# A change to a kernel

A Trainium2 kernel in Tile. Each change is traced through the code before it is run; then its result is given, and at the end why.

## The inputs

From the reference program:

~~~python
D_MODEL = 2048
BATCH = 1
SEQ = 512
DEPTH = 2
EPS = 1e-6
Q_BLOCK = 128
NEG_INF = -1e30
FORCE = 1e9
NSA_HEADS = 16
NSA_GROUPS = 2
NSA_HPG = NSA_HEADS // NSA_GROUPS
NSA_DK = 64
NSA_DV = 64
NSA_CMP_HID = 64
CMP_LEN = 32
CMP_STRIDE = 16
SLC_LEN = 64
SLC_TOPK = 16
WINDOW = 512
MLA_HEADS = 8
Q_LORA = 512
KV_LORA = 512
QK_NOPE = 128
QK_ROPE = 64
V_HEAD = 128
ROPE_THETA = 10000.0
RWKV_HEAD = 64
RWKV_HEADS = D_MODEL // RWKV_HEAD
DECAY_LORA = 96
A_LORA = 96
LNX_EPS = 64e-5
NSA_Q_W = NSA_HEADS * NSA_DK
NSA_KV_W = 6 * NSA_GROUPS * NSA_DK
NSA_G_W = 3 * NSA_HEADS
NSA_Z_W = NSA_HEADS * NSA_DV
MLA_QA_W = Q_LORA
MLA_KVA_W = KV_LORA + QK_ROPE
MLA_Z_W = MLA_HEADS * V_HEAD
IN0_SIZES = (NSA_Q_W, NSA_KV_W, NSA_G_W, NSA_Z_W, MLA_QA_W, MLA_KVA_W, MLA_Z_W)
IN0_W = NSA_Q_W + NSA_KV_W + NSA_G_W + NSA_Z_W + MLA_QA_W + MLA_KVA_W + MLA_Z_W
MIX0_W = NSA_HEADS * NSA_DV + MLA_HEADS * V_HEAD
kernel_name = "nsa_mla_rwkv7_adaln_hybrid"
~~~

The reference program's inputs, by name, type and shape:

~~~text
x: float32 [1, 512, 2048]
c: float32 [1, 2048]
norm_g: float32 [2, 2048]
ada_w: float32 [2, 2048, 6144]
ada_b: float32 [2, 6144]
final_g: float32 [2048]
a_w_in: float32 [1, 2048, 4976]
a_w_out: float32 [1, 2048, 2048]
nsa_pe_k: float32 [1, 32, 64]
nsa_w1_k: float32 [1, 32, 64, 64]
nsa_b1_k: float32 [1, 64]
nsa_w2_k: float32 [1, 64, 64]
nsa_pe_v: float32 [1, 32, 64]
nsa_w1_v: float32 [1, 32, 64, 64]
nsa_b1_v: float32 [1, 64]
nsa_w2_v: float32 [1, 64, 64]
mla_qa_g: float32 [1, 512]
mla_w_qb: float32 [1, 512, 1536]
mla_kva_g: float32 [1, 512]
mla_w_kvb: float32 [1, 512, 2048]
r_mu: float32 [1, 6, 2048]
r_w_r: float32 [1, 2048, 2048]
r_w_k: float32 [1, 2048, 2048]
r_w_v: float32 [1, 2048, 2048]
r_w_z: float32 [1, 2048, 2048]
r_w_o: float32 [1, 2048, 2048]
r_w0: float32 [1, 2048]
r_w1: float32 [1, 2048, 96]
r_w2: float32 [1, 96, 2048]
r_a0: float32 [1, 2048]
r_a1: float32 [1, 2048, 96]
r_a2: float32 [1, 96, 2048]
r_k_k: float32 [1, 2048]
r_k_a: float32 [1, 2048]
r_r_k: float32 [1, 2048]
r_lnx_g: float32 [1, 2048]
r_lnx_b: float32 [1, 2048]
~~~

## The kernel

This version passes the check below. Parts that the changes do not touch are left out, as marked.

~~~python
import math
from contextlib import ExitStack
import concourse.bass as bass
import concourse.tile as tile
from concourse import mybir
from concourse._compat import with_exitstack
F32 = mybir.dt.float32
R32 = mybir.dt.float32r
BF16 = mybir.dt.bfloat16
AF = mybir.ActivationFunctionType
ALU = mybir.AluOpType
AX = mybir.AxisListType
PSUM = bass.MemoryType.PSUM
DRAM = bass.MemoryType.DRAM
P = 128
D = 2048
S = 512
KT = D // P
EPS = 1e-6
NEG = -1e30
VEC = {}
_n = 0
# ... lines 23 to 27 left out
NVEC = _n
C_ID, C_ONE, C_BD, C_CEN = 0, 128, 256, 384
NCA = 512
A_DIST, A_CMP, A_ROW = 0, 512, 640
NC0 = 644
M_MM, M_CQ, M_SQ, M_CK, M_SK = 0, 512, 1024, 1536, 2048
NCM = 2560
B_GM, B_AM, B_SCAN = 0, 128, 192
NC1 = 704
@with_exitstack
def _trunk(ctx, tc, d, out, stop=None):
    nc = tc.nc
    def pool(**k):
        return tc.tile_pool(reuse_waits="tile", **k)
    cp = ctx.enter_context(pool(name="cp", bufs=1))
    dr = ctx.enter_context(tc.tile_pool(name="dr", bufs=1, space=DRAM))
    vec = cp.tile([P, NVEC], F32, name="vec")
    nc.sync.dma_start(vec, d["vec"])
    ca = cp.tile([P, C_BD], F32, name="ca")
    nc.sync.dma_start(ca, d["ca"][:, :C_BD])
    ident, ones = ca[:, C_ID:C_ID + P], ca[:, C_ONE:C_ONE + P]
    bdr = cp.tile([P, 2 * P], R32, name="bdr")
    with pool(name="cin", bufs=1) as cin:
        bdt = cin.tile([P, 2 * P], F32, name="bdt")
# ... lines 52 to 54 left out
    epst = cp.tile([P, 2], F32, name="epst")
    nc.vector.memset(epst[:, 0:1], EPS)
    nc.vector.memset(epst[:, 1:2], 64e-5)
    zero = cp.tile([P, 1], F32, name="zero")
    nc.vector.memset(zero, 0.0)
    mod = cp.tile([P, 2, 48], F32, name="mod")
    gs = cp.tile([P, 2, KT], F32, name="gs")
    def v_(name, i=0, n=1):
        o = VEC[name] + i
        return vec[:, o:o + n]
    def f32(ap):
        return ap.bitcast(F32)
    def split(hi, lo, src):
        nc.scalar.activation(hi, src, AF.Copy)
        nc.vector.tensor_tensor(lo, src, f32(hi), op=ALU.subtract)
    wraw = ctx.enter_context(pool(name="wraw", bufs=2))
    whl = ctx.enter_context(pool(name="whl", bufs=3))
    wcount = [0]
    def uid():
        wcount[0] += 1
        return wcount[0]
    def wload(src, kt, f, whole=0):
        u = uid()
        raw = wraw.tile([P, 1024], F32, tag="raw", name=f"raw{u}")
        hi = whl.tile([P, 1024], R32, tag="wh", name=f"wh{u}")
        lo = whl.tile([P, 1024], R32, tag="wl", name=f"wl{u}")
        n = kt * f
        nc.sync.dma_start(raw[:, :n], src)
        split(hi[:, whole:n], lo[:, whole:n], raw[:, whole:n])
        if whole:
            return hi, lo, raw
        v = lambda t: t[:, :n].rearrange("p (k f) -> p k f", f=f)
        return v(hi), v(lo)
    def bdmm(ps, mat, hi, lo):
        nc.tensor.matmul(ps, mat, hi, start=True, stop=False)
        nc.tensor.matmul(ps, mat, lo, start=False, stop=True)
    def mm3(ps, ah, al, bh, bl, start, stop_):
        nc.tensor.matmul(ps, ah, bh, start=start, stop=False)
        nc.tensor.matmul(ps, al, bh, start=False, stop=False)
        nc.tensor.matmul(ps, ah, bl, start=False, stop=stop_)
    def project(ps, src, xh, xl, kts=KT, f=P):
        step = max(1, 1024 // f)
        for k0 in range(0, kts, step):
            n = min(step, kts - k0)
            wh, wl = wload(src[:, k0 * f:(k0 + n) * f], n, f)
            for k in range(n):
                kk = k0 + k
                mm3(ps, wh[:, k, :], wl[:, k, :], xh[kk], xl[kk], kk == 0, kk == kts - 1)
    class Tiles:
        def __init__(self, src, xh, xl, ps, n=2, total=KT, first=True):
            self.a, self.ps, self.n, self.total, self.first, self.done = (src, xh, xl), ps, n, total, first, {}
        def __getitem__(self, p):
            src, xh, xl = self.a
            if p not in self.done:
                lead = p == 0 and self.first or p == self.total - self.n
                js = range(p, p + self.n) if lead else [p]
                pss = [self.ps(j) for j in js]
                for k0 in range(0, KT, 8):
# ... lines 113 to 117 left out
                self.done.update(zip(js, pss))
            return self.done.pop(p)
    class Ada:
        def __init__(self, bufs, n=1024, i0=0, i1=D, where=None):
            self.stack = ExitStack()
            self.n, self.i0, self.i1 = n, i0, i1
            self.pool = where or self.stack.enter_context(pool(name=f"ada{uid()}", bufs=bufs, side="right"))
            self.bufs = bufs
            self.sc = self.pool.tile([P, i1 - i0], F32, tag="adac", name=f"sc{uid()}", bufs=1)
            nc.sync.dma_start(self.sc, d["c"][i0:i1].partition_broadcast(P))
            for o in range(0, i1 - i0, n):
                hs = self.sc[:, o:o + n]
                th = self.tile()
                nc.scalar.activation(th, hs, AF.Tanh, scale=0.5)
                nc.vector.scalar_tensor_tensor(hs, th, 1.0, hs, op0=ALU.add, op1=ALU.mult)
        def tile(self):
            return self.pool.tile([P, self.n], F32, tag="adaw", name=f"adaw{uid()}", bufs=self.bufs)
        def col(self, layer, j):
            m = mod[:, layer, j:j + 1]
            for i in range(self.i0, self.i1, self.n):
                w = self.tile()
                nc.sync.dma_start(w, d["ada"][layer, j][:, i:i + self.n])
                nc.vector.tensor_tensor_reduce(w, w, self.sc[:, i - self.i0:i - self.i0 + self.n], 0.5,
                                               v_("ada_b", layer * 48 + j) if i == 0 else m,
                                               op0=ALU.mult, op1=ALU.add, accum_out=m)
        def scale_shift(self, layer, kt):
            self.col(layer, kt)
            self.col(layer, KT + kt)
            gain(layer, kt)
    def gain(layer, kt):
        nc.vector.scalar_tensor_tensor(gs[:, layer, kt:kt + 1], mod[:, layer, KT + kt:KT + kt + 1], 1.0,
                                       v_("norm_g", layer * KT + kt), op0=ALU.add, op1=ALU.mult)
    def rstd_of(pool, ps, n, eps, name):
        rs = pool.tile([P, S], F32, tag="rsr", bufs=1, name=f"rs_{name}")
        nc.scalar.activation(rs, ps, AF.Sqrt, bias=eps, scale=1.0 / n)
        nc.vector.reciprocal(rs, rs)
        return rs
    x1d = dr.tile([KT, P, S], F32, name="x1d")
    yd = dr.tile([KT, P, S], F32, name="yd")
    latd = dr.tile([8, P, S], F32, name="latd")
    szd = dr.tile([8, P, S], F32, name="szd")
    rsd = dr.tile([2, P, S], F32, name="rsd")
    kped = dr.tile([P, S], F32, name="kped")
    H = ExitStack()
    c0p = H.enter_context(pool(name="c0p", bufs=1, side="right"))
    c0 = c0p.tile([P, NC0], F32, name="c0")
    hp = H.enter_context(pool(name="hp", bufs=1, side="right"))
    hh = [hp.tile([P, S], R32, name=f"hh{k}") for k in range(KT)]
    hl = [hp.tile([P, S], R32, name=f"hl{k}") for k in range(KT)]
    ssl = [hp.tile([P, S], F32, name=f"ssl{i}") for i in range(2)]
    ada = Ada(6)
    with ExitStack() as st0:
        xp = st0.enter_context(pool(name="xp", bufs=1))
        tp = st0.enter_context(pool(name="tp", bufs=2))
        xt = [xp.tile([P, S], F32, name=f"xt{k}") for k in range(KT)]
        for k in range(KT):
            nc.sync.dma_start(xt[k], d["x"][k])
        with pool(name="pss0", bufs=1, space=PSUM) as pss:
            ss = pss.tile([P, S], F32, name="ss0")
            for k in range(KT):
                sq = tp.tile([P, S], F32, tag="t", name=f"sq{k}")
                nc.scalar.activation(sq, xt[k], AF.Square)
                nc.tensor.matmul(ss, ones, sq, start=k == 0, stop=k == KT - 1)
            rs = rstd_of(tp, ss, D, epst[:, 0:1], "x0")
        psk = st0.enter_context(pool(name="psk", bufs=1, space=PSUM))
        acc = [psk.tile([P, S], F32, name=f"acc{j}") for j in range(8)]
        for k in range(KT):
            ada.scale_shift(0, k)
            t = tp.tile([P, S], F32, tag="t", name=f"t{k}")
            nc.gpsimd.tensor_tensor(t, xt[k], rs, op=ALU.mult)
            h = tp.tile([P, S], F32, tag="h", name=f"h{k}")
            nc.scalar.activation(h, t, AF.Identity, bias=mod[:, 0, k:k + 1], scale=gs[:, 0, k:k + 1])
            split(hh[k], hl[k], h)
            wh, wl = wload(d["win_a"][k], 1, 1024)
# ... lines 192 to 195 left out
        for j in range(8):
            t = tp.tile([P, S], F32, tag="t", name=f"lt{j}")
            if j % 2:
                nc.vector.tensor_copy(t, acc[j])
            else:
                nc.scalar.activation(t, acc[j], AF.Copy)
            nc.sync.dma_start(latd[j], t)
            sq = tp.tile([P, S], F32, tag="h", name=f"sql{j}") if j % 4 else ssl[j // 4]
            nc.scalar.activation(sq, t, AF.Square)
            if j % 4:
                nc.vector.tensor_tensor(ssl[j // 4], ssl[j // 4], sq, op=ALU.add)
    ada.stack.close()
    with ExitStack() as L0:
        pp = L0.enter_context(pool(name="pp", bufs=2, space=PSUM))
# ... lines 210 to 213 left out
        PIECES = (([(0, 0, 2), (1, 1, 1)],), ([(0, 2, 2), (1, 2, 2)], [(2, 2, 2), (3, 3, 1)]))
        def scores_exp(ps, bias, n, scale, pt, sums):
            mn = at.tile([P, 1], F32, tag="mn", name=f"mn{uid()}", bufs=6)
            nc.vector.tensor_tensor_reduce(pt, ps, bias, -scale, 3e38, op0=ALU.add, op1=ALU.min, accum_out=mn)
            nc.scalar.activation(pt, pt, AF.Exp, bias=mn, scale=-1.0, accum_out=sums)
        def pv(o, piece, blocks, vh, vl, first, last, nm):
            ncol = sum(n for _, _, n in piece) * P
            pt = ppt.tile([P, S], F32, tag="pt", name=f"pt_{nm}")
# ... lines 222 to 226 left out
            th = at.tile([P, S], R32, tag="pth", bufs=3, name=f"pth_{nm}")
            tl = at.tile([P, S], R32, tag="ptl", bufs=3, name=f"ptl_{nm}")
# ... lines 229 to 239 left out
        with ExitStack() as ns:
            n1 = ns.enter_context(pool(name="n1", bufs=1))
            V = [n1.tile([P, 4, 2, 2, 64], R32, name=f"V{i}") for i in range(2)]
            gt = n1.tile([P, 4, 48], F32, name="gt")
            vc_h = n1.tile([P, 2, P], R32, name="vc_h")
            KC = 32 + 1024
            Kh = [n1.tile([P, KC], R32, name=f"Kh{g}") for g in range(2)]
            Kl = [n1.tile([P, KC], R32, name=f"Kl{g}") for g in range(2)]
            with pool(name="n3", bufs=1) as n3:
                for tb2 in range(2):
                    pst = [pp.tile([P, S], F32, tag="pj", name=f"pst{tb2}{u}") for u in range(2)]
# ... lines 251 to 266 left out
                for i in range(2):
                    ps = pp.tile([P, S], F32, tag="pj", name=f"ps_k{i}")
                    project(ps, d["win_b"][11 + i], hh, hl)
                    pk = ps.rearrange("p (j t) -> p j t", t=P)
                    for g in range(2):
# ... lines 272 to 275 left out
                        nc.scalar.activation(kv(Kh[g])[og], pk[gr], AF.Copy)
                        nc.vector.tensor_tensor(kv(Kl[g])[gr], pk[gr], f32(kv(Kh[g]))[gr], op=ALU.subtract)
                        nc.vector.tensor_tensor(kv(Kl[g])[og], pk[gr], f32(kv(Kh[g]))[gr], op=ALU.subtract)
                w2 = n3.tile([P, 2, 64], F32, name="w2")
                nc.sync.dma_start(w2, d["cw2"])
                pe = n3.tile([P, 2, 32], F32, name="pe")
                nc.sync.dma_start(pe, d["cpe"])
                for i in range(2):
                    ps = pp.tile([P, S], F32, tag="pj", name=f"ps_c{i}")
                    project(ps, d["win_b"][9 + i], hh, hl)
                    raw = n3.tile([P, S], F32, tag="craw", name=f"craw{i}")
                    nc.scalar.activation(raw, ps, AF.Copy)
                    w1 = n3.tile([P, 32, 64], F32, tag="cw1", name=f"cw1{i}")
                    nc.sync.dma_start(w1, d["cw1"][i])
                    im = n3.tile([P, 32, 31], F32, tag="cim", name=f"cim{i}")
                    rv = raw.rearrange("p (m b) -> p b m", b=16)
                    for a in range(2):
                        nc.vector.tensor_tensor(im[:, 16 * a:16 * a + 16], rv[:, :, a:a + 31],
                                                pe[:, i, 16 * a:16 * a + 16][:, :, None].to_broadcast([P, 16, 31]), op=ALU.add)
                    hid = n3.tile([P, 31], F32, tag="chid", name=f"chid{i}")
                    tnh = n3.tile([P, 31], F32, tag="ctnh", name=f"ctnh{i}")
                    ph = psc.tile([P, S], F32, tag="sc", name=f"ph{i}")
                    for l in range(32):
                        for g in range(2):
                            gr = slice(64 * g, 64 * g + 64)
                            nc.tensor.matmul(ph[gr, :31], w1[gr, l], im[gr, l], start=l == 0, stop=l == 31)
                    nc.scalar.activation(hid, ph[:, :31], AF.Identity, bias=v_("b1_k" if i == 0 else "b1_v"))
                    nc.scalar.activation(tnh, hid, AF.Tanh, scale=0.5)
                    nc.vector.scalar_tensor_tensor(hid, tnh, 1.0, hid, op0=ALU.add, op1=ALU.mult)
                    nc.vector.tensor_scalar(hid, hid, 0.5, None, op0=ALU.mult)
                    pc = psc.tile([P, S], F32, tag="sc", name=f"pc{i}")
                    if i == 0:
# ... lines 308 to 310 left out
                        for g in range(2):
# ... lines 312 to 316 left out
                            nc.scalar.activation(Kh[g][og, :31], pc[gr, :31], AF.Copy)
                            nc.vector.tensor_tensor(Kl[g][gr, :31], pc[gr, :31], f32(Kh[g])[gr, :31], op=ALU.subtract)
                            nc.vector.tensor_tensor(Kl[g][og, :31], pc[gr, :31], f32(Kh[g])[gr, :31], op=ALU.subtract)
                    else:
                        pc2 = psc.tile([P, S], F32, tag="sc", name="pc2")
                        pcg = (pc, pc2)
                        for g in range(2):
                            gr = slice(64 * g, 64 * g + 64)
                            nc.tensor.matmul(pcg[g][:31, :64], hid[gr], w2[gr, 1], start=True, stop=True)
                        nc.vector.tensor_copy(vc_h[:96], zero[:96, :, None].to_broadcast([96, 2, P]))
                        for g in range(2):
                            nc.scalar.activation(vc_h[0:31, g, :64], pcg[g][:31, :64], AF.Copy)
                            nc.scalar.activation(vc_h[64:95, g, :64], pcg[g][:31, :64], AF.Copy)
                            nc.vector.tensor_tensor(vc_h[32:63, g, :64], pcg[g][:31, :64], f32(vc_h)[0:31, g, :64], op=ALU.subtract)
            n2 = ns.enter_context(pool(name="n2", bufs=1))
            def nsa_proj(hpair):
                g = hpair // 4
                ps = pp.tile([P, S], F32, tag="pj", name=f"ps_q{hpair}")
                project(ps, d["win_b"][13 + hpair], hh, hl)
                qs_ = []
                for u in range(2):
                    gr = slice(64 * u, 64 * u + 64)
                    og = slice(64 - 64 * u, 128 - 64 * u)
                    q = n2.tile([P, S], R32, tag=f"qst{u}", name=f"qst{hpair}{u}", bufs=2)
                    nc.scalar.activation(q[gr], ps[gr], AF.Copy)
                    nc.vector.tensor_tensor(q[og], ps[gr], f32(q)[gr], op=ALU.subtract)
                    qs_.append(q)
                ps = pp.tile([P, S], F32, tag="pj", name=f"ps_nz{hpair}")
                project(ps, d["win_b"][21 + hpair], hh, hl)
                tz = n2.tile([P, S], F32, tag="tz", name=f"tz{hpair}")
                nc.scalar.activation(tz, ps, AF.Tanh, scale=0.5)
                szs = []
                for u in range(2):
                    gr = slice(64 * u, 64 * u + 64)
                    sz = n2.tile([64, S], F32, tag=f"nsz{u}", bufs=2, name=f"nsz{hpair}{u}")
                    nc.vector.scalar_tensor_tensor(sz, tz[gr], 1.0, ps[gr], op0=ALU.add, op1=ALU.mult)
                    szs.append(sz)
                return qs_, szs
            def nsa_attn(hpair, qs_, szs):
                g = hpair // 4
                y = at.tile([P, S], F32, tag="y", bufs=1, name=f"yn{hpair}")
                for u in range(2):
# ... lines 359 to 362 left out
                    bias = n2.tile([P, S + P], F32, tag="bias", name=f"bias{head}", bufs=2)
                    nc.gpsimd.tensor_scalar(bias, c0[:, A_DIST:A_DIST + S + P], slope, 1.0, op0=ALU.mult, op1=ALU.mult)
                    o = po.tile([P, S], F32, tag="o", name=f"o{nm}")
                    pc = psc.tile([P, S], F32, tag="sc", name=f"sc_c{nm}")
# ... lines 367 to 370 left out
                    cs = at.tile([P, 4, 32], F32, tag="cs", name=f"cs{nm}")
                    cm = at.tile([P, 4, 4], F32, tag="cm", name=f"cm{nm}")
                    nc.vector.tensor_tensor(cs.rearrange("p b n -> p (b n)"), pc[:, :P], bias[:, S:], op=ALU.add)
                    nc.vector.tensor_reduce(cm[:, 0], cs, axis=AX.X, op=ALU.max)
                    nc.vector.tensor_tensor(cs, cs, cm[:, 0][:, :, None].to_broadcast([P, 4, 32]), op=ALU.subtract)
                    nc.scalar.activation(cs, cs, AF.Exp, scale=0.125)
                    nc.vector.tensor_reduce(cm[:, 1], cs, axis=AX.X, op=ALU.add)
                    nc.vector.reciprocal(cm[:, 2], cm[:, 1])
                    nc.vector.tensor_tensor(cm[:, 3], cm[:, 2], gt[:, :, 3 * head], op=ALU.mult)
                    pcm = at.tile([P, 4, 3, 32], F32, tag="pcm", bufs=1, name=f"pcm{nm}")
                    for r in range(3):
                        nc.gpsimd.tensor_tensor(pcm[:, :, r], cs, cm[:, 3][:, :, None].to_broadcast([P, 4, 32]), op=ALU.mult)
                    ptc = ppt.tile([P, S], F32, tag="pt", name=f"ptc{nm}")
                    for qb in range(4):
                        nc.tensor.transpose(ptc[:96, qb * P:(qb + 1) * P], pcm[:, qb].rearrange("p r n -> p (r n)"), ident)
                    pch = at.tile([96, S], R32, tag="pch", bufs=1, name=f"pch{nm}")
                    nc.scalar.activation(pch, ptc[:96], AF.Copy)
                    nc.vector.tensor_tensor(pch[64:96], ptc[64:96], f32(pch)[64:96], op=ALU.subtract)
                    nc.tensor.matmul(o, vc_h[:96, g], pch, start=True, stop=False)
                    for qbp in range(2):
                        sums = at.tile([P, 4], F32, tag="sums4", name=f"sums{nm}{qbp}", bufs=4)
                        pb = {}
                        for i in range(2):
# ... lines 394 to 396 left out
                            for b in range(2):
                                ps = psc.tile([P, S], F32, tag="sc", name=f"sc{nm}{qb}{b}")
# ... lines 399 to 401 left out
                                pt = at.tile([P, S], F32, tag="p", name=f"p{nm}{qb}{b}", bufs=8)
                                scores_exp(ps[:, :n], bias[:, S - n:S], n, 0.125, pt[:, :n], sums[:, 2 * i + b:2 * i + b + 1])
                                pb[i, b] = pt
                        rec = at.tile([P, 2, 2], F32, tag="rec4", name=f"rec{nm}{qbp}", bufs=4)
                        nc.vector.reciprocal(rec.rearrange("p i b -> p (i b)"), sums)
                        nc.vector.tensor_tensor(rec, rec, gt[:, 2 * qbp:2 * qbp + 2, 3 * head + 1:3 * head + 3], op=ALU.mult)
                        for b in range(2):
# ... lines 409 to 412 left out
                            for ip, piece in enumerate(PIECES[qbp]):
                                pv(o, piece, lambda j, q_: pb[q_ % 2, b][:, j * P:(j + 1) * P],
                                   lambda j: V[b][:, j, g].rearrange("p a d -> p (a d)"), None,
                                   False, qbp == 1 and b == 1 and ip == 1, f"{nm}{qbp}{b}{ip}")
                    ol = at.tile([64, S], F32, tag="ol", name=f"ol{nm}", bufs=1)
                    nc.scalar.activation(ol, o[64:], AF.Copy)
                    nc.vector.tensor_tensor(ol, o[:64], ol, op=ALU.add)
                    nc.vector.tensor_tensor(y[64 * u:64 * u + 64], ol, szs[u], op=ALU.mult)
                nc.sync.dma_start(yd[hpair], y)
            def gate_mla(head):
                if head == 8:
                    ps = pp.tile([P, S], F32, tag="pj", name="ps_kpe")
                    project(ps, d["win_b"][0], hh, hl)
                    kpe = n2.tile([P, S], F32, tag="sz", bufs=2, name="kpe")
                    nc.scalar.activation(kpe, ps, AF.Copy)
                    nc.sync.dma_start(kped, kpe)
                    return
                ps = pp.tile([P, S], F32, tag="pj", name=f"ps_z{head}")
                project(ps, d["win_b"][1 + head], hh, hl)
                sz = n2.tile([P, S], F32, tag="sz", bufs=2, name=f"sz{head}")
                nc.scalar.activation(sz, ps, AF.Tanh, scale=0.5)
                nc.vector.scalar_tensor_tensor(sz, sz, 1.0, ps, op0=ALU.add, op1=ALU.mult)
                nc.sync.dma_start(szd[head], sz)
            SCHED = ((8, 0, 1), (2,), (3,), (4,), (5,), (6,), (7,), ())
            pend = nsa_proj(0)
            for i in range(2):
                ss = po.tile([P, S], F32, tag="o", name=f"ssl{i}")
                nc.tensor.matmul(ss, ones, ssl[i], start=True, stop=True)
                nc.sync.dma_start(rsd[i], rstd_of(n2, ss, 512, epst[:, 0:1], f"l{i}"))
            for hpair in range(8):
# ... lines 443 to 446 left out
                if hpair % 4 == 0:
                    ad1 = Ada(2, 512, 256 * hpair, 256 * hpair + 1024, where=n2)
                for j in range(8 * (hpair % 4), 8 * (hpair % 4) + 8):
                    ad1.col(1, j)
                for head in SCHED[hpair]:
                    gate_mla(head)
        H.close()
        ada = Ada(3)
        NH = ExitStack()
        nhp = NH.enter_context(pool(name="nhp", bufs=1, side="right"))
        nh = [nhp.tile([P, S], R32, name=f"nh{j}") for j in range(8)]
        nl = [nhp.tile([P, S], R32, name=f"nl{j}") for j in range(8)]
        for i in (1, 0):
            rs = nhp.tile([P, S], F32, tag="rsl", name=f"rsl{i}")
            nc.sync.dma_start(rs, rsd[i])
            for j in range(4 * i, 4 * i + 4):
                lt = nhp.tile([P, S], F32, tag="lat", name=f"lat{j}", bufs=3)
                nc.sync.dma_start(lt, latd[j])
                nc.vector.scalar_tensor_tensor(lt, lt, v_(("qa_g", "kva_g")[i], j % 4), rs, op0=ALU.mult, op1=ALU.mult)
                split(nh[j], nl[j], lt)
        with ExitStack() as ml:
            m1 = ml.enter_context(pool(name="m1", bufs=1))
            m2 = ml.enter_context(pool(name="m2", bufs=1))
            cm_ = m1.tile([P, NCM], F32, name="cm_")
            nc.sync.dma_start(cm_, d["cm"])
            ps = at.tile([P, S], F32, tag="p", bufs=8, name="kpe_in")
            nc.sync.dma_start(ps, kped)
            kr = at.tile([P, S], F32, tag="p", bufs=8, name="kr")
            kr2 = at.tile([P, S], F32, tag="p", bufs=8, name="kr2")
            nc.vector.tensor_tensor(kr[:64], ps[:64], cm_[:64, M_CK:M_CK + S], op=ALU.mult)
            nc.vector.tensor_tensor(kr2[:64], ps[64:], cm_[64:, M_SK:M_SK + S], op=ALU.mult)
            nc.vector.tensor_tensor(kr[:64], kr[:64], kr2[:64], op=ALU.add)
            krh = [m1.tile([P, S], R32, name=f"krh{i}") for i in range(2)]
            krl = [m1.tile([P, S], R32, name=f"krl{i}") for i in range(2)]
            for i in range(2):
                nc.vector.tensor_copy(krh[i], zero.to_broadcast([P, S]))
                nc.vector.tensor_copy(krl[i], zero.to_broadcast([P, S]))
                for s_ in range(2):
# ... lines 485 to 487 left out
                    full = at.tile([P, S], F32, tag="p", bufs=8, name=f"kfull{i}{s_}")
                    nc.scalar.activation(full[o:o + 32], src, AF.Copy)
                    nc.vector.tensor_tensor(krl[i][o:o + 32], full[o:o + 32], f32(krh[i])[o:o + 32], op=ALU.subtract)
            scale = 192 ** -0.5
            def pair(hpair):
                wh, wl = wload(d["wkvb_v"][hpair], 4, 256)
                vh = m2.tile([P, 4, 256], R32, tag="vh", bufs=2, name=f"vh{hpair}")
                vl = m2.tile([P, 4, 256], R32, tag="vl", bufs=2, name=f"vl{hpair}")
                for tb in range(0, 4, 2):
                    ps = pp.tile([P, S], F32, tag="pj", name=f"ps_v{hpair}{tb}")
# ... lines 498 to 504 left out
                ps = pp.tile([P, S], F32, tag="pj", name=f"ps_qr{hpair}")
                project(ps, d["wqb"][8 + hpair], nh, nl, kts=4)
                t1 = m2.tile([P, S], F32, tag="qr1", name=f"qr1{hpair}")
                t2 = m2.tile([P, S], F32, tag="qr2", name=f"qr2{hpair}")
                nc.vector.tensor_tensor(t1, ps, cm_[:, M_CQ:M_CQ + S], op=ALU.mult)
                nc.vector.tensor_tensor(t2[:64], ps[64:], cm_[64:, M_SQ:M_SQ + S], op=ALU.mult)
                nc.vector.tensor_tensor(t2[64:], ps[:64], cm_[:64, M_SQ:M_SQ + S], op=ALU.mult)
                nc.vector.tensor_tensor(t1, t1, t2, op=ALU.add)
                qrh = m2.tile([P, S], R32, tag="qrh", bufs=2, name=f"qrh{hpair}")
                qrl = m2.tile([P, S], R32, tag="qrl", bufs=2, name=f"qrl{hpair}")
                split(qrh, qrl, t1)
                return vh, vl, qrh, qrl
            def proj(head):
                nm = f"m{head}"
                qk = []
                for w_, xs, c_ in (("q", 0, "wqb"), ("k", 4, "wkvb_k")):
                    ps = pp.tile([P, S], F32, tag="pj", name=f"ps_{w_}{nm}")
                    project(ps, d[c_][head], nh[xs:xs + 4], nl[xs:xs + 4], kts=4)
                    a = m2.tile([P, S], R32, tag=f"{w_}h", name=f"{w_}h{nm}", bufs=3)
                    b = m2.tile([P, S], R32, tag=f"{w_}l", name=f"{w_}l{nm}", bufs=3)
                    split(a, b, ps)
                    qk.append((a, b))
                sz = m2.tile([P, S], F32, tag="sz", name=f"sz{nm}", bufs=2)
                nc.sync.dma_start(sz, szd[head])
                return qk, sz
            def attend(head, vh, vl, qrh, qrl, qk, sz):
                u, nm = head % 2, f"m{head}"
                (qh, ql), (kh, kl) = qk
                o = po.tile([P, S], F32, tag="o", name=f"o{nm}")
                first = True
                for qbp in range(2):
                    sums = at.tile([P, 2], F32, tag="sums", name=f"sums{nm}{qbp}", bufs=4)
                    pb = []
                    for i in range(2):
# ... lines 539 to 541 left out
                        ps = psc.tile([P, S], F32, tag="sc", name=f"sc{nm}{qb}")
                        mm3(ps[:, :n], qh[:, qs], ql[:, qs], kh[:, :n], kl[:, :n], True, False)
                        mm3(ps[:, :n], qrh[:, qs], qrl[:, qs], krh[u][:, :n], krl[u][:, :n], False, True)
                        pt = at.tile([P, S], F32, tag="p", name=f"p{nm}{qb}", bufs=8)
# ... lines 546 to 548 left out
                    rec = at.tile([P, 2], F32, tag="rec", name=f"rec{nm}{qbp}", bufs=4)
# ... lines 550 to 559 left out
                y = at.tile([P, S], F32, tag="y", bufs=1, name=f"y{nm}")
                nc.vector.tensor_tensor(y, o, sz, op=ALU.mult)
                nc.sync.dma_start(yd[8 + head], y)
                for k in range(2):
                    ada.col(0, 2 * KT + 2 * head + k)
            nxt = pair(0), [proj(0)]
            for hp in range(4):
# ... lines 567 to 571 left out
                while run:
                    run = [g for g in run if next(g, 0) is None]
        NH.close()
    X1 = ExitStack()
    x1p = X1.enter_context(pool(name="x1p", bufs=1, side="right"))
    x1 = [x1p.tile([P, S], F32, name=f"x1_{k}") for k in range(KT)]
    with ExitStack() as so:
        yp = so.enter_context(pool(name="yp", bufs=1))
        y2 = so.enter_context(pool(name="y2", bufs=3))
        pw = so.enter_context(pool(name="pw", bufs=4, space=PSUM))
        ssq = x1p.tile([P, S], F32, name="ssq")
        yh, yl = [], []
        for k in range(KT):
            t = y2.tile([P, S], F32, tag="yl_", name=f"yld{k}")
            nc.sync.dma_start(t, yd[k])
            a = yp.tile([P, S], R32, name=f"yh{k}")
            b = yp.tile([P, S], R32, name=f"yl{k}")
# ... lines 589 to 591 left out
        ot_ = Tiles(d["wout"], yh, yl, lambda j: pw.tile([P, S], F32, tag="pw", name=f"pw{j}"))
        for j in range(KT):
            xr = y2.tile([P, S], F32, tag="xr", name=f"xr{j}")
            nc.sync.dma_start(xr, d["x"][j])
            ps = ot_[j]
            nc.vector.scalar_tensor_tensor(x1[j], ps, mod[:, 0, 2 * KT + j:2 * KT + j + 1], xr, op0=ALU.mult, op1=ALU.add)
            nc.sync.dma_start(x1d[j], x1[j])
            sq = y2.tile([P, S], F32, tag="sq", name=f"sq1_{j}")
            nc.scalar.activation(sq if j else ssq, x1[j], AF.Square)
            if j:
                (nc.gpsimd if j < KT - 1 else nc.vector).tensor_tensor(ssq, ssq, sq, op=ALU.add)
            gain(1, j)
    if stop == "x1":
        for k in range(KT):
            nc.sync.dma_start(out[k], x1[k])
        X1.close()
        ada.stack.close()
        return
    CE = math.exp(-0.5)
    NP, NC_, C = KT, 8, 64
    scr = lambda n, *shape: dr.tile(list(shape), F32, name=n)
# ... lines 613 to 618 left out
    unu, unt = scr("unu", 4, P, 1024), scr("unt", 4, 64, 1024)
    c1p = ctx.enter_context(pool(name="c1p", bufs=1))
    c1 = c1p.tile([P, NC1], F32, name="c1")
    nc.sync.dma_start(c1, d["c1"])
    gm, am, smask = c1[:, B_GM:B_GM + P], c1[:, B_AM:B_AM + C], c1[:, B_SCAN:B_SCAN + S]
    omu = c1p.tile([P, 96], F32, name="omu")
    nc.vector.tensor_scalar(omu, v_("mu", 0, 96), -1.0, 1.0, op0=ALU.mult, op1=ALU.add)
    nw0 = c1p.tile([P, 32], F32, name="nw0")
    nc.vector.tensor_scalar(nw0, v_("w0", 0, 32), -1.0, None, op0=ALU.mult)
    oka = c1p.tile([P, 16], F32, name="oka")
    nc.vector.tensor_scalar(oka, v_("k_a", 0, 16), -1.0, 1.0, op0=ALU.mult, op1=ALU.add)
    dm = c1p.tile([P, NP, NC_], F32, name="dm")
    xv = ctx.enter_context(pool(name="xv", bufs=16))
    bp = ctx.enter_context(pool(name="bp2", bufs=2))
    def mix(i, k, h, eng, hi=None, lo=None):
        t = bp.tile([P, S], F32, tag="mx", name=f"mx{i}_{k}")
        m = i * KT + k
        if eng == "pool":
            nc.gpsimd.tensor_scalar(t, h[:, 1:], omu[:, m:m + 1], 1.0, op0=ALU.mult, op1=ALU.mult)
        else:
            nc.scalar.activation(t, h[:, 1:], AF.Identity, scale=omu[:, m:m + 1])
        nc.vector.scalar_tensor_tensor(t, h[:, :S], v_("mu", m), t, op0=ALU.mult, op1=ALU.add)
        if hi is not None:
            split(hi, lo, t)
        return t
    def sigmoid(t):
        nc.scalar.activation(t, t, AF.Ln, bias=1.0)
        nc.scalar.activation(t, t, AF.Exp, scale=-1.0)
    def xtile(n):
        return (xv.tile([P, S], R32, tag="xh", name=f"xh{n}"), xv.tile([P, S], R32, tag="xl", name=f"xl{n}"))
    def htile(n):
        h = bp.tile([P, S + 1], F32, tag="hin", name=f"hin{n}")
        nc.vector.memset(h[:, 0:1], 0.0)
        return h
    def version(i):
        his, los = [], []
        for k in range(KT):
            hi, lo = xtile(f"{i}_{k}")
            h = htile(f"{i}_{k}")
            nc.sync.dma_start(h[:, 1:], hd[k])
            mix(i, k, h, "act", hi, lo)
            his.append(hi)
            los.append(lo)
        return his, los
    with ExitStack() as kp:
        lp = kp.enter_context(pool(name="lp", bufs=1))
# ... lines 665 to 668 left out
        pss = pa.tile([P, S], F32, tag="pa", name="pss1")
        nc.tensor.matmul(pss, ones, ssq, start=True, stop=True)
        rs = rstd_of(bp, pss, D, epst[:, 0:1], "x1")
        plo = [pl.tile([P, S], F32, tag="pl", name=f"ps_lora{i}") for i in range(2)]
        acck = [pj.tile([P, S], F32, tag="pj", name=f"ps_k1_{j}") for j in range(2)]
        acck += [pi.tile([P, S], F32, tag="pi", name=f"ps_k1_{j}") for j in (2, 3)]
        xk = ([], [])
        with pool(name="sp", bufs=2) as sp:
            for k in range(KT):
                h = sp.tile([P, S + 1], F32, tag="h", name=f"hn{k}", bufs=3)
                nc.gpsimd.memset(h[:, 0:1], 0.0)
                t = sp.tile([P, S], F32, tag="t", name=f"t1_{k}")
                nc.gpsimd.tensor_tensor(t, x1[k], rs, op=ALU.mult)
                nc.scalar.activation(h[:, 1:], t, AF.Identity, bias=mod[:, 1, k:k + 1], scale=gs[:, 1, k:k + 1])
                nc.sync.dma_start(hd[k], h[:, 1:])
                nc.gpsimd.tensor_tensor(t, h[:, :S], h[:, 1:], op=ALU.subtract)
                mix1 = lambda i: (sp.tile([P, S], F32, tag="m", name=f"m{i}_{k}", bufs=3), v_("mu", i * KT + k))
                wh, wl, raw = wload(d["win_k"][k], 1, 704, whole=192)
                hi, lo = xtile(f"2_{k}")
                x, mu = mix1(2)
                nc.vector.scalar_tensor_tensor(x, t, mu, h[:, 1:], op0=ALU.mult, op1=ALU.add)
                split(hi, lo, x)
                xk[0].append(hi)
# ... lines 692 to 695 left out
                for i, o in ((1, 0), (4, 96)):
                    x, mu = mix1(i)
                    nc.vector.scalar_tensor_tensor(x, t, mu, h[:, 1:], op0=ALU.mult, op1=ALU.add)
                    nc.tensor.matmul(plo[o // 96][:96], raw[:, o:o + 96], x, start=k == 0, stop=k == KT - 1)
        X1.close()
        ada.stack.close()
        lora = []
        for i in range(2):
            t = lp.tile([96, S], F32, tag="lt", name=f"lt{i}")
            nc.scalar.activation(t, plo[i][:96], AF.Copy if i else AF.Tanh)
            hi = lp.tile([96, S], R32, name=f"lh{i}")
            lo = lp.tile([96, S], R32, name=f"ll{i}")
# ... lines 708 to 711 left out
        u4 = lp.tile([P, 4, NC_, C], F32, name="u4")
        nc.gpsimd.memset(u4, 0.0)
        def blocks(g, h, b, b2):
            o = 64 * h + 32 * b
            return atd[g, o:o + 32, :, :, 32 * b2:32 * b2 + 32].rearrange("s r c t -> s (r c) t")
        def inverse(g):
            U = kw.tile([P, 32, 32], F32, tag="U", name=f"U{g}", bufs=1)
# ... lines 719 to 723 left out
            tmp = kw.tile([P, 16 * 16], F32, tag="Ut", name=f"Ut{g}", bufs=1)
            for s_ in range(1, 31):
                n = 31 - s_
                tv = tmp[:, :s_ * n].rearrange("p (a b) -> p a b", b=n)
                nc.gpsimd.tensor_tensor(tv, U[:, :s_, s_:s_ + 1].to_broadcast([P, s_, n]),
                                        U[:, s_:s_ + 1, s_ + 1:].to_broadcast([P, s_, n]), op=ALU.mult)
                nc.gpsimd.tensor_tensor(U[:, :s_, s_ + 1:], U[:, :s_, s_ + 1:], tv, op=ALU.add)
            return U
        def store(g, U):
            T = kw.tile([64, 32, 32], F32, tag="v1", name=f"T{g}", bufs=1)
            nc.gpsimd.tensor_copy(T, U[:64].rearrange("p s t -> p t s"))
            nc.gpsimd.dma_start(unu[g], U.rearrange("p s t -> p (s t)"))
            nc.gpsimd.dma_start(unt[g], T.rearrange("p s t -> p (s t)"))
        def inverse2(g):
            t11, t12, v1 = (kw.tile([P, 32, 32], F32, tag=n, name=f"inv2{n}_{g}", bufs=1) for n in ("t11", "t12", "v1"))
# ... lines 739 to 747 left out
            for h in range(2):
                lo, hi = slice(64 * h, 64 * h + 32), slice(64 * h + 32, 64 * h + 64)
                for q in range(2):
                    qs = slice(16 * q, 16 * q + 16)
                    pv1 = pi.tile([P, 16, 32], F32, tag="pi", name=f"pv1_{g}{h}{q}")
# ... lines 753 to 755 left out
                for q in range(2):
                    qs = slice(16 * q, 16 * q + 16)
                    pu = pi.tile([P, 16, 32], F32, tag="pi", name=f"pu_{g}{h}{q}")
# ... lines 759 to 762 left out
        kt = Tiles(d["rwk"], *xk, lambda p: pj.tile([P, S], F32, tag="pj", name=f"ps_k1_{p + 4}"), total=NP - 4, first=False)
        l2 = []
        T_ = lambda n, p, shape=(P, S), **k: kw.tile(list(shape), F32, tag=n, name=f"{n}{p}", **k)
        c3 = lambda ap: ap.rearrange("p (c t) -> p c t", t=C)
        def keys(p):
            vp = lambda n: v_(n, p)
            if p % 2 == 0:
                l2.clear()
                for n_ in ("rw2", "ra2"):
                    raw = lp.tile([96, 256], F32, tag="l2raw", name=f"l2raw{n_}{p}")
                    nc.sync.dma_start(raw, d[n_][:, p * P:(p + 2) * P])
                    hi = lp.tile([96, 256], R32, tag=f"l2h{n_}", name=f"l2h{n_}{p}")
                    lo = lp.tile([96, 256], R32, tag=f"l2l{n_}", name=f"l2l{n_}{p}")
                    split(hi, lo, raw)
                    l2.append((hi, lo))
            ps = acck[p] if p < 4 else kt[p - 4]
            cs = slice((p % 2) * P, (p % 2 + 1) * P)
            pu_ = []
            for i in range(2):
                u = pl.tile([P, S], F32, tag="pl", name=f"pl{p}{i}")
# ... lines 783 to 787 left out
            L = th
            nc.vector.tensor_tensor_scan(L, smask, th, 0.0, op0=ALU.mult, op1=ALU.add)
            ep = T_("ep", p, (P, NC_, C + 1))
            nc.vector.memset(ep[:, :, 0:1], 1.0)
# ... lines 792 to 801 left out
            nc.scalar.activation(kk, ps, AF.Identity, scale=vp("k_k"))
            sq = T_("sq", p)
            nc.scalar.activation(sq, kk, AF.Square)
            sqh, sql = (kw.tile([P, S], R32, tag=f"sq{i}", name=f"sq{i}_{p}", bufs=1) for i in range(2))
            split(sqh, sql, sq)
            km = T_("km", p)
            nc.scalar.activation(km, ta, AF.Identity, bias=oka[:, p:p + 1], scale=vp("k_a"))
            nc.vector.tensor_tensor(km, ps, km, op=ALU.mult)
            return ep, em, ta, kk, sq, sqh, sql, km
        def chunks(p, ep, em, ta, kk, sq, sqh, sql, km):
            pn = pa.tile([P, S], F32, tag="pa", name=f"pn{p}")
            bdmm(pn, bdr, sqh, sql)
            nc.vector.tensor_scalar(sq, pn, 1e-24, None, op0=ALU.max)
            nc.scalar.activation(sq, sq, AF.Ln)
            nc.scalar.activation(sq, sq, AF.Exp, scale=-0.5)
            nc.vector.tensor_tensor(kk, kk, sq, op=ALU.mult)
            bk = T_("bk", p, (P, NC_, 2, C), bufs=1)
            bh = bk[:, :, 0]
# ... lines 820 to 826 left out
            pn = pa.tile([P, S], F32, tag="pa", name=f"pat{p}")
# ... lines 828 to 832 left out
            at_ = T_("at", p, (P, NC_, C), bufs=1)
            nc.vector.tensor_tensor(at_, pn.rearrange("p (c t) -> p c t", t=C), am[:, None, :].to_broadcast([P, NC_, C]), op=ALU.mult)
            nc.sync.dma_start(atd[p // 4, :, p % 4], at_)
        nxt = keys(0)
        for p in range(NP):
# ... lines 838 to 841 left out
            if p % 4 == 3:
                if p > 4:
                    store(p // 4 - 1, U)
                U = inverse(p // 4)
# ... lines 846 to 848 left out
        vt_ = Tiles(d["rwv"], *xv_, lambda p: pj.tile([P, S], F32, tag="pj", name=f"ps_v1_{p}"))
        for p in range(NP):
            ps = vt_[p]
            vf = kw.tile([P, S], F32, tag="th", name=f"vf{p}")
            nc.scalar.activation(vf, ps, AF.Copy)
            nc.sync.dma_start(vfd[p], vf)
            pt = pl.tile([P, S], F32, tag="pl", name=f"pvt{p}")
            for b in range(4):
                nc.tensor.transpose(pt[:, b * P:(b + 1) * P], vf[:, b * P:(b + 1) * P], ident)
            vt = kw.tile([P, S], F32, tag="ta", name=f"vt{p}")
# ... lines 859 to 868 left out
    with ExitStack() as rp:
# ... lines 870 to 874 left out
        py = rp.enter_context(pool(name="pyr", bufs=2, space=PSUM))
        A_, B_ = slice(0, 64), slice(64, 128)
        HEADS = ((0, A_, B_), (1, B_, A_))
        c3 = lambda ap: ap.rearrange("p (c t) -> p c t", t=C)
        rt_ = Tiles(d["rwr"], *version(0), lambda p: pj.tile([P, S], F32, tag="pj", name=f"ps_r1_{p}"))
        def prepare(p, sa):
            ps = rt_[p]
            ep = r2.tile([P, S], F32, tag="epr", name=f"epr_{p}")
# ... lines 883 to 885 left out
            W = lambda n, *shape, **k: rw.tile([P, *shape], F32, tag=n, name=f"{n}_{p}", **k)
# ... lines 887 to 899 left out
            rk = r2.tile([P, S], F32, tag="rk", name=f"rk_{p}")
# ... lines 901 to 903 left out
            rkh, rkl = (r2.tile([P, S], R32, tag=f"rkp{i}", name=f"rk{i}_{p}") for i in range(2))
            split(rkh, rkl, rk)
            pb = pg.tile([P, S], F32, tag="g", name=f"pb{p}")
            bdmm(pb, bdr, rkh, rkl)
            nc.vector.tensor_tensor(vf, pb, vf, op=ALU.mult)
            for hf in range(2):
                for u, own, oth in HEADS:
                    g = pg.tile([P, 4, P], F32, tag="g", name=f"g{p}{hf}{u}")
# ... lines 912 to 917 left out
            for u, own, oth in HEADS:
                g = pg.tile([P, S], F32, tag="g", name=f"gt{p}{u}")
# ... lines 920 to 923 left out
        def states(q):
            return [rw.tile([P, 2, NC_, C], F32, tag=f"sa{u}", name=f"sa{u}_{q}", bufs=2) for u in range(2)]
        def recur(q, sa, ops):
            PU = [(i, u, own) for i in range(2) for u, own, _ in HEADS]
            for u, own, oth in HEADS:
                nc.vector.memset(sa[u][own, :, 0], 0.0)
            y = [py.tile([P, S], F32, tag="y", name=f"y{q}{i}") for i in range(2)]
            for c in range(NC_):
                cc = slice(c * C, c * C + C)
                px = pc.tile([P, 2, C], F32, tag="c", name=f"px{q}{c}")
                for i, u, own in PU:
                    nc.tensor.matmul(px[own, i], ops[i][0][u][:, c, :C], sa[u][:, i, c], start=True, stop=True)
                xn = r2.tile([P, 2, C], F32, tag="xn", name=f"xn{q}{c}", bufs=2)
# ... lines 937 to 939 left out
                if c < NC_ - 1:
                    t = r2.tile([P, 2, C], F32, tag="sd", name=f"sd{q}{c}", bufs=2)
                    for u, own, oth in HEADS:
                        nc.vector.tensor_tensor(t[own], sa[u][own, :, c], dm[own, 2 * q:2 * q + 2, c:c + 1].to_broadcast([64, 2, C]), op=ALU.mult)
                pa_ = pc.tile([P, 2, C], F32, tag="c", name=f"psa{q}{c}")
# ... lines 945 to 948 left out
                if c < NC_ - 1:
                    pd = pc.tile([P, 2, C], F32, tag="c", name=f"psd{q}{c}")
# ... lines 951 to 959 left out
        def norm(p, y, vf):
            part = lambda i, n: r2.tile([P, S], R32, tag=f"ysp{i}", name=f"ysp{i}{n}_{p}")
            yh_, yl_ = part(0, "y"), part(1, "y")
            split(yh_, yl_, y)
            pm = pg.tile([P, S], F32, tag="g", name=f"pm{p}")
            bdmm(pm, cenr, yh_, yl_)
            yc = r2.tile([P, S], F32, tag="yc", name=f"yc{p}")
            nc.vector.tensor_copy(yc, pm)
            ys = r2.tile([P, S], F32, tag="ys", name=f"ys{p}")
# ... lines 969 to 971 left out
            pm = pg.tile([P, S], F32, tag="g", name=f"pq{p}")
# ... lines 973 to 991 left out
        zt_ = Tiles(d["rwz"], *version(5), lambda p: pj.tile([P, S], F32, tag="pj", name=f"ps_z1_{p}"))
        for p in range(NP):
            ps = zt_[p]
            t = r2.tile([P, S], F32, tag="epr", name=f"zt{p}")
# ... lines 996 to 999 left out
    with ExitStack() as fo:
# ... lines 1001 to 1005 left out
        for k in range(KT):
            a = f2.tile([P, S], F32, tag="ya", bufs=3, name=f"ya{k}")
            b = f2.tile([P, S], F32, tag="yb", bufs=3, name=f"yb{k}")
# ... lines 1009 to 1011 left out
            hi = xv.tile([P, S], R32, tag="xh", name=f"oyh{k}")
            lo = xv.tile([P, S], R32, tag="xl", name=f"oyl{k}")
# ... lines 1014 to 1016 left out
        ada = Ada(4)
        ssq = x2p.tile([P, S], F32, name="ssqf")
        x2 = []
        ot_ = Tiles(d["rwo"], yh, yl, lambda j: pw.tile([P, S], F32, tag="pw", name=f"pwo{j}"))
        for j in range(KT):
            xr = f2.tile([P, S], F32, tag="xr", name=f"xrf{j}")
# ... lines 1023 to 1025 left out
            x = x2p.tile([P, S], F32, name=f"x2_{j}")
            nc.vector.scalar_tensor_tensor(x, ps, mod[:, 1, 2 * KT + j:2 * KT + j + 1], xr, op0=ALU.mult, op1=ALU.add)
            sq = f2.tile([P, S], F32, tag="sqf", name=f"sqf{j}") if j else ssq
# ... lines 1029 to 1032 left out
        ss = psf.tile([P, S], F32, name="ssf")
        nc.tensor.matmul(ss, ones, ssq, start=True, stop=True)
        rs = rstd_of(f2, ss, D, epst[:, 0:1], "f")
# ... lines 1036 to 1039 left out
def _layout(inp):
    import numpy as np
    f = lambda n: np.asarray(inp[n])
    A = {}
# ... lines 1044 to 1052 left out
    def tiles(w, cols):
        K = w.shape[0]
        t = w[:, np.asarray(cols).reshape(-1)].reshape(K // P, P, len(cols), -1)
        return t.transpose(2, 1, 0, 3).reshape(len(cols), P, -1)
# ... lines 1057 to 1124 left out
def _program(arrays, **kw):
    import concourse.bacc as bacc
    nc = bacc.Bacc("TRN2", target_bir_lowering=False, num_devices=1)
    d = {k: nc.dram_tensor(f"in_{k}", v.shape, F32, kind="ExternalInput").ap() for k, v in arrays.items()}
    out = nc.dram_tensor("out_t", (KT, P, S), F32, kind="ExternalOutput").ap()
    with tile.TileContext(nc) as tc:
        _trunk(tc, d, out, **kw)
    return nc
def kernel(**inputs):
    import numpy as np
    from concourse.bass_utils import run_bass_kernel_spmd
    arrays = _layout(inputs)
    nc = _program(arrays)
    r = run_bass_kernel_spmd(nc, [{f"in_{k}": v for k, v in arrays.items()}], core_ids=[0])
    o = r.results[0]["out_t"]
    return np.ascontiguousarray(o.reshape(D, S).T)[None]
~~~

## The check

Each version is built for the chip and then run in the instruction-level simulator with its race detector on. The run must end, and the outputs must be finite and agree with the reference within bounds. A version can fail by a data race, a semaphore race, a deadlock, NaN or inf, wrong values, a read of memory that it has not written, or a refusal by the build. The simulator fills memory that was never written with NaN and refuses most reads of bytes that still belong to an earlier tile. Tile gives a tile its slot at its first write; tiles of one tag take their slots in the order in which the code first writes them, while other ready work may be reordered; a deadlock over slots is found when the kernel is built.

## Change 1, to the kernel above

~~~diff
--- before.py
+++ after.py
@@ -35,7 +35,7 @@
 B_GM, B_AM, B_SCAN = 0, 128, 192
 NC1 = 704
 @with_exitstack
-def _trunk(ctx, tc, d, out, stop=None):
+def _trunk(ctx, tc, d, out):
     nc = tc.nc
     def pool(**k):
         return tc.tile_pool(reuse_waits="tile", **k)
@@ -451,6 +451,8 @@
                 for head in SCHED[hpair]:
                     gate_mla(head)
         H.close()
+        SQ = ExitStack()
+        ssq = SQ.enter_context(pool(name="sqp", bufs=1, side="right")).tile([P, S], F32, name="ssq")
         ada = Ada(3)
         NH = ExitStack()
         nhp = NH.enter_context(pool(name="nhp", bufs=1, side="right"))
@@ -572,14 +574,10 @@
                 while run:
                     run = [g for g in run if next(g, 0) is None]
         NH.close()
-    X1 = ExitStack()
-    x1p = X1.enter_context(pool(name="x1p", bufs=1, side="right"))
-    x1 = [x1p.tile([P, S], F32, name=f"x1_{k}") for k in range(KT)]
     with ExitStack() as so:
-        yp = so.enter_context(pool(name="yp", bufs=1))
-        y2 = so.enter_context(pool(name="y2", bufs=3))
+        y2 = so.enter_context(pool(name="y2", bufs=3, side="right"))
+        yp = so.enter_context(pool(name="yp", bufs=1, side="right"))
         pw = so.enter_context(pool(name="pw", bufs=4, space=PSUM))
-        ssq = x1p.tile([P, S], F32, name="ssq")
         yh, yl = [], []
         for k in range(KT):
             t = y2.tile([P, S], F32, tag="yl_", name=f"yld{k}")
@@ -594,19 +592,15 @@
             xr = y2.tile([P, S], F32, tag="xr", name=f"xr{j}")
             nc.sync.dma_start(xr, d["x"][j])
             ps = ot_[j]
-            nc.vector.scalar_tensor_tensor(x1[j], ps, mod[:, 0, 2 * KT + j:2 * KT + j + 1], xr, op0=ALU.mult, op1=ALU.add)
-            nc.sync.dma_start(x1d[j], x1[j])
-            sq = y2.tile([P, S], F32, tag="sq", name=f"sq1_{j}")
-            nc.scalar.activation(sq if j else ssq, x1[j], AF.Square)
+            x1 = y2.tile([P, S], F32, tag="x1", name=f"x1_{j}")
+            nc.vector.scalar_tensor_tensor(x1, ps, mod[:, 0, 2 * KT + j:2 * KT + j + 1], xr, op0=ALU.mult, op1=ALU.add)
+            nc.sync.dma_start(x1d[j], x1)
+            sq = y2.tile([P, S], F32, tag="sq", name=f"sq1_{j}") if j else ssq
+            nc.scalar.activation(sq, x1, AF.Square)
             if j:
                 (nc.gpsimd if j < KT - 1 else nc.vector).tensor_tensor(ssq, ssq, sq, op=ALU.add)
             gain(1, j)
-    if stop == "x1":
-        for k in range(KT):
-            nc.sync.dma_start(out[k], x1[k])
-        X1.close()
-        ada.stack.close()
-        return
+    ada.stack.close()
     CE = math.exp(-0.5)
     NP, NC_, C = KT, 8, 64
     scr = lambda n, *shape: dr.tile(list(shape), F32, name=n)
@@ -677,8 +671,9 @@
             for k in range(KT):
                 h = sp.tile([P, S + 1], F32, tag="h", name=f"hn{k}", bufs=3)
                 nc.gpsimd.memset(h[:, 0:1], 0.0)
-                t = sp.tile([P, S], F32, tag="t", name=f"t1_{k}")
-                nc.gpsimd.tensor_tensor(t, x1[k], rs, op=ALU.mult)
+                t = sp.tile([P, S], F32, tag="t", bufs=4, name=f"t1_{k}")
+                nc.sync.dma_start(t, x1d[k])
+                nc.gpsimd.tensor_tensor(t, t, rs, op=ALU.mult)
                 nc.scalar.activation(h[:, 1:], t, AF.Identity, bias=mod[:, 1, k:k + 1], scale=gs[:, 1, k:k + 1])
                 nc.sync.dma_start(hd[k], h[:, 1:])
                 nc.gpsimd.tensor_tensor(t, h[:, :S], h[:, 1:], op=ALU.subtract)
@@ -697,8 +692,7 @@
                     x, mu = mix1(i)
                     nc.vector.scalar_tensor_tensor(x, t, mu, h[:, 1:], op0=ALU.mult, op1=ALU.add)
                     nc.tensor.matmul(plo[o // 96][:96], raw[:, o:o + 96], x, start=k == 0, stop=k == KT - 1)
-        X1.close()
-        ada.stack.close()
+        SQ.close()
         lora = []
         for i in range(2):
             t = lp.tile([96, S], F32, tag="lt", name=f"lt{i}")
~~~

### Trace

1. Hunks in order.
   - `_trunk` loses `stop`.
   - After `H.close()`, a new right-side pool `sqp` holds `ssq` ([P,512] F32, 2048 bytes per partition), opened below `ada` and `NH`.
   - The `X1` pool (16 x1 tiles plus ssq) is removed; `y2` and `yp` move to the right side, `y2` first.
   - In the wout loop, x1 becomes a rotating tag `x1` (3 slots), and `sq` is allocated only for j>0.
   - The `stop` block is removed and `ada.stack.close()` comes earlier.
   - In the `sp` loop, `t` gets 4 slots, is loaded from `x1d[k]`, and is multiplied in place.
   - `X1.close()` and the old ada close are replaced by `SQ.close()`.

2. `stop`: does a caller still pass it? `kernel` calls `_program(arrays)` with no keywords, so `_trunk(tc, d, out, **kw)` gets none. Closed.

3. Pool order on the right side: is it last-in, first-out? It opens sqp, ada, nhp; `NH.close()` pops nhp; y2 and yp open and the `so` stack pops yp, then y2; `ada.stack.close()` pops ada; `SQ.close()` pops sqp. The printed pools between (`c1p`, `xv`, `bp2`, `lp`, `sp`) take the default side. The order is sound.

4. Is `ada` used after its earlier close? The printed uses are `ada.col(0, 2 * KT + 2 * head + k)` in `attend` and, much later, a fresh `Ada(4)`. The wout loop calls `gain(1, j)`, which reads `mod` and `v_` only. No printed line needs the closed pool.

5. wout loop by hand.
   - j=0: x1 takes its first slot, VectorE writes it from one PSUM operand, an SBUF tensor and a [P,1] scalar. DMA copies it to `x1d[0]`, and ScalarE squares it into `ssq`. That is the first write of `ssq`.
   - j=1: a `sq` tile is written, then GpSimd adds it into `ssq`; all operands are SBUF, which GpSimd may touch.
   - j=3: x1 reuses the j=0 slot, after the Square and the store to `x1d[0]` release it.
   - j=15: VectorE does the last add.
   Each access is through a tracked tile, so Tile emits the waits. No fault.

6. `sp` loop: who writes `x1d[k]` before it is read? `nc.sync.dma_start(x1d[j], x1)` writes all 16 rows in the earlier loop. The Trainium skill says one queue does not order a DMA read behind an earlier DMA write; a completion wait is required. `x1d` is a tile of `dr`, so the RAW edge is tracked and the wait emitted.
   - k=0: DMA fills t, GpSimd computes t*rs in place (each core on its own partitions), ScalarE makes h, GpSimd overwrites t with the difference, VectorE reads it in three mixes.
   - k=4: the load waits for t of k=0 to be released, which needs only work of k=0 and `rs`. `rs` needs `ssq`, finished before this loop.
   - k=15: the same with the slot of k=11.
   No cycle appears.

7. `ssq` lifetime: `nc.tensor.matmul(pss, ones, ssq, ...)` stands before the `sp` loop, and `SQ.close()` after it. The read falls inside the pool's life.

8. Space in and after `so`: the X1 pool gave back 17 × 2048 = 34816 bytes. y2 gains one tag, 6144; sp gains 4096; ada's 20480 is freed before the RWKV pools. These phases shrink or stay easier.

9. Space during MLA: `sqp` is opened before `ada` and stays open beneath `NH`, so it adds 2048 where X1 did not yet exist. Is there room? Small tiles are padded to 32 bytes per partition.
   - cp: ca 1024, bdr 1024, epst 32, zero 32, mod 384, gs 128 = 2624. vec: NVEC is left out, but printed uses need at least norm_g 32, ada_b 96, qa_g 4, kva_g 4, b1 2, mu 96, w0 32, k_a 16, k_k 16 = 298 columns, 1192 bytes, padded 1216. cp is at least 3840.
   - wraw 2 × 4096 = 8192; whl 2 × 3 × 4096 = 24576. Running 36608.
   - at, printed tags: p 8 × 2048 = 16384; pth and ptl 12288; y, pch, ol 6144; pcm 1536; mn 192; sums4, rec4, sums, rec 4 × 128 = 512; cs and cm at one slot each 576. Total 37632. Running 74240. The `at` pool line is left out; its default count affects only cs and cm here.
   - m1: cm_ 10240, krh and krl 4 × 2048 = 8192; 18432. Running 92672.
   - m2: vh 8192, vl 8192, qr1 and qr2 4096, qrh and qrl 8192, qh/ql/kh/kl 4 × 3 × 2048 = 24576, sz 4096; 57344. Running 150016.
   - right: ada adac 8192 plus adaw 3 × 4096 = 20480; nhp 16 × 2048 + rsl 2048 + lat 3 × 2048 = 40960. Running 211456.

10. The limit: the Trainium skill's SBUF page gives 224 KiB active less 16 KiB of DMA-descriptor scratch, about 208 KiB, or 212992 bytes. Before the change, 211456 leaves 1536 bytes at most. With two slots for cs and cm, suggested by the explicit `bufs=1` on neighbouring tags, it is 212032 and leaves 960. So the earlier kernel fits, and no more than narrowly.

11. Is the count credible? The NSA phase serves as a check.
   - Left base 74240 to 74816.
   - n1: V 8192, gt 768, vc_h 1024, Kh/Kl 4 × 4224 = 16896; 26880.
   - n2: qst 8192, tz 2048, nsz 8192, bias 5120, sz 4096, rsr 2048, adac 4096, adaw 4096; 37888.
   - right: c0 2576, hh/hl 65536, ssl 4096; 72208.
   - Sum 211216 to 211792, again just under 212992.
   Two phases packed to the same edge agree with that limit.

12. After the change the MLA phase needs 211456 + 2048 = 213504 bytes at least, 512 above 212992, and 1088 above with two slots for cs and cm. Columns of vec not visible here only raise it. Could `sqp` share bytes with another pool? It is open from after `H.close()` to `SQ.close()`, so ada, nhp, m1, m2 and at are all open at once with it. That `ssq` is first written only after `NH.close()` does not shorten the pool's life.

13. Weighing: the data flow through `x1d`, `t` and `ssq` is ordered, and pool closing is nested properly. The one fault is space: 2 KiB of `sqp` live through MLA attention, where under 1.5 KiB remained. It would be met at build, before any simulation, on every schedule. The residual doubt is that the limit is given as approximate. The forecast is a build refusal for lack of SBUF space.

Verdict before the run: the build refuses it (chance of passing: 23 in 100).

### Result

The version was refused by the build.

~~~text
ValueError: Not enough space for pool "m2" with 56 kb per partition, max_allocated=0 in MemoryType.SB. There was 54.53125 kb per partition left
  Pool allocated at kernel.py:471
  line 1131, in kernel: nc = _program(arrays)
  line 1125, in _program: _trunk(tc, d, out, **kw)
~~~

## Trying a fix

Steps 9 and 12 found this fault. The message's `m2` needs 56 KiB, step 9's 57344 bytes, with 54.53125 KiB left: 1504 bytes short. Removing the 2048 bytes of `sqp` leaves 544 spare. `sqp` must open after MLA, below which `ada` can already be closed.

~~~diff
--- before.py
+++ after.py
@@ -452,6 +452,4 @@
                     gate_mla(head)
         H.close()
-        SQ = ExitStack()
-        ssq = SQ.enter_context(pool(name="sqp", bufs=1, side="right")).tile([P, S], F32, name="ssq")
         ada = Ada(3)
         NH = ExitStack()
@@ -575,4 +573,7 @@
                     run = [g for g in run if next(g, 0) is None]
         NH.close()
+    ada.stack.close()
+    SQ = ExitStack()
+    ssq = SQ.enter_context(pool(name="sqp", bufs=1, side="right")).tile([P, S], F32, name="ssq")
     with ExitStack() as so:
         y2 = so.enter_context(pool(name="y2", bufs=3, side="right"))
@@ -601,5 +602,4 @@
                 (nc.gpsimd if j < KT - 1 else nc.vector).tensor_tensor(ssq, ssq, sq, op=ALU.add)
             gain(1, j)
-    ada.stack.close()
     CE = math.exp(-0.5)
     NP, NC_, C = KT, 8, 64
~~~

MLA returns to its earlier space, with 544 bytes spare. On the right, `nhp` and `ada` close before `sqp`, `y2` and `yp` open, so closing stays nested; 20480 bytes of `ada` also leave the wout phase. The last printed use of this `ada` is `ada.col` in `attend`. Left-out lines 589 to 591 likely only split and append. A space or ordering fault hidden in later phases is the remaining risk. Chance of passing: 86 in 100.

The patched version passed the check.

The run confirms that the fault was space: `m2` now fits, and the nesting of `ada`, `sqp`, `y2` and `yp` passes the check; it was not run on a chip. The patch cures the fault and keeps the change. "must open after MLA" is too strong: a 2048-byte `lat` slot would also cover the shortage. Lines 589 to 591 were guessed at.

## Why change 1 failed

The deciding rule comes from the message: a pool must fit into what the open pools leave. By the same count a pool holds its bytes while it is open, even before the first write of its tile. In the earlier kernel `ssq` came from `x1p`, opened only after `NH.close()`, so it never stood beside `m2`; that protected these lines.

On a chip. The build refuses this version, so no program exists and nothing reaches a chip.

The trace in hindsight. The forecast was right. Steps 9, 10 and 12 decided it: the 57344 bytes for `m2` agree with the message, and the excess of 512 bytes was given as a minimum. The room before the change, "1536 bytes at most", was really 544. One figure slips in step 11: "c0 2576" should be 2592 under the 32-byte padding the trace uses, making the sum 211232 to 211808; nothing rests on it. Steps 9 and 11 could not see `NVEC` or the `at` pool line, and step 10 guessed two slots for `cs` and `cm`; the result does not show that split. The doubt in step 13 about the approximate limit is settled: the pool did not fit. The patched version bears out the trace's reading that the data flow through `x1d`, `t` and `ssq` is ordered, since it passed the check with those lines kept.

To carry over. When a tile moves into a pool opened earlier, add its bytes to every phase that pool now spans, not only to the phase where the tile is used, and compare with the tightest one.
